# A change to a kernel

A Trainium2 kernel in raw Bass. Each change is traced through the code before it is run; then its result is given, and at the end why.

## The inputs

From the reference program:

~~~python
D_MODEL = 1024
BATCH = 1
SEQ = 512
DEPTH = 2
HEAD_DIM = 64
MIX_WIDTH = D_MODEL
ATT_Q_HEADS = (MIX_WIDTH // 2) // HEAD_DIM
ATT_KV_HEADS = 2
ATT_GROUP = ATT_Q_HEADS // ATT_KV_HEADS
ATT_WIDTH = ATT_Q_HEADS * HEAD_DIM
ATT_KV_WIDTH = ATT_KV_HEADS * HEAD_DIM
WINDOW = 128
BLOCK = 128
RWKV_HEADS = (MIX_WIDTH // 4) // HEAD_DIM
RWKV_WIDTH = RWKV_HEADS * HEAD_DIM
DECAY_LORA = 64
ICLR_LORA = 64
GATE_LORA = 128
RWKV_GN_EPS = 64e-5
CONV_WIDTH = MIX_WIDTH - ATT_WIDTH - RWKV_WIDTH
CONV_K = 3
ATT_PROJ_WIDTH = ATT_WIDTH + 2 * ATT_KV_WIDTH
RWKV_SIZES = (RWKV_WIDTH, RWKV_WIDTH, RWKV_WIDTH, DECAY_LORA, ICLR_LORA, GATE_LORA)
RWKV_PROJ_WIDTH = 3 * RWKV_WIDTH + DECAY_LORA + ICLR_LORA + GATE_LORA
CONV_PROJ_WIDTH = 3 * CONV_WIDTH
PROJ_WIDTH = ATT_PROJ_WIDTH + RWKV_PROJ_WIDTH + CONV_PROJ_WIDTH
D_FF = 2816
N_MOD = 9
EPS = 1e-6
DEPTH_2 = 1
DSA_PATTERNS = ((128, 1), (512, 4), (2048, 16))
DSA_GROUPS = 3
DSA_HEADS = 8
DSA_HEAD_DIM = 64
DSA_BLOCK = 128
def setup_inputs(seed=0):
    out = dict(first_inputs(seed))
    for name, value in second_inputs(seed + 1).items():
        if name != "x":
            out[name + "_2"] = value
    return out
def setup_inputs(seed=0):
    import zlib
    import numpy as np
    out = dict(_drawn_inputs(seed))
    spreads = {}
    factors = {'att_q_gain': 6.126,
     'att_k_gain': 6.606,
     'att_sinks': 3.67,
     'rwkv_w_w2': 8.0,
     'rwkv_a0': 3.192,
     'rwkv_a_w2': 3.246,
     'rwkv_gn_w': 3.021,
     'rwkv_gn_b': 8.0,
     'gdn_norm_w_2': 6.229,
     'w_up_a_2': 2.825}
    for name, (base, spread) in spreads.items():
        noise = np.random.default_rng([zlib.crc32(name.encode()), seed]).standard_normal(out[name].shape)
        drawn = base * np.exp(spread * noise) if base else spread * noise
        out[name] = jnp.asarray(drawn.astype(out[name].dtype))
    for name, factor in factors.items():
        out[name] = (out[name] * factor).astype(out[name].dtype)
    return out
~~~

## The kernel

This version passes the check below. Parts that the changes do not touch are left out, as marked.

~~~python
import math
from contextlib import ExitStack
import concourse.bass as bass
from concourse import mybir
F32 = mybir.dt.float32
F32R = mybir.dt.float32r
ALU = mybir.AluOpType
ACT = mybir.ActivationFunctionType
AX = mybir.AxisListType
P = 128
T = 512
D = 1024
# ... lines 13 to 16 left out
DEPTH = 2
# ... lines 18 to 46 left out
        self.per, self.pairs = per, pairs
# ... lines 48 to 50 left out
        self.low, self.up, self.more = low, up, more
# ... lines 52 to 62 left out
        self.eng, self.sem, self.n = eng, sem, 0
# ... lines 64 to 69 left out
HD = 64
NB = T // P
PAIRS = 4
# ... lines 73 to 75 left out
LEVELS = 5
S1, S2, O_BANK, E_BANK, LEVEL_BANK = 0, 1, 2, 3, 4
# ... lines 78 to 90 left out
VEC2_AT = {k: sum(list(VEC2.values())[:i]) for i, k in enumerate(VEC2)}
NVEC2 = sum(VEC2.values())
POOL_MIX = 12
MIX_ORDER = (4, 5, 0, 1, 2, 3, 6, 7, 8, 9, 10, 11, 12, 13, 14, 15, 16, 17, 18, 19)
ATT_SLOT = 7
# ... lines 96 to 101 stand in the diff
        for f in (2 * l, 2 * l + 1):
            if f % 2:
# ... lines 104 to 109 left out
    phases += [("gdn_in", 0, 6, WIDE), ("gdn_ba", 0, 1, KD * P), ("dsa_z", 0, 2, WIDE), ("gdn_z", 0, 2, WIDE)]
# ... lines 111 to 118 left out
    with ExitStack() as ctx:
        def sb(name, shape, dt=F32):
            return ctx.enter_context(nc.sbuf_tensor(name, shape, dt))
        def sem(name):
            return ctx.enter_context(nc.semaphore(name))
# ... lines 124 to 134 left out
        eps = sb("eps", [P, 1])
# ... lines 136 to 142 left out
        warm = sb("warm", [P, 1])
# ... lines 144 to 155 left out
        def tiles(name, first, count, shape=None, dt=F32):
            used[0] = first * T
            assert first + count <= TT, name
            return place(name, shape or [P, count, T], dt)
# ... lines 160 to 218 left out
        gd_conv_out = [tiles(name, at, 4) for name, at in (("gd_q", 20), ("gd_k", 24), ("gd_v", 40))]
        gd_q, gd_k, gd_v = gd_conv_out
        gd_kq = tiles("gd_kq", 12, 8, [P, 2, PAIRS, T])
        gd_rows = tiles("gd_rows", 32, 3, [P, 3, T])
        sel_head = tiles("sel_head", 44, 1, [P, 8, HD])
        sel_pair = tiles("sel_pair", 45, 1, [P, PAIRS, P])
# ... lines 225 to 231 stand in the diff
        gd_v1 = tiles("gd_v1", 33, 1, [P, 4, 2, HD])
        gd_e = tiles("gd_e", 34, 1, [P, 4, 2, HD])
# ... lines 234 to 247 left out
        def gz(j):
            slot = (start_of["gdn_z", 0] + j // 2) % 2
            return w_raw[:, slot, MERGE:WIDE] if j % 2 == 0 else spare[slot][:]
# ... lines 251 to 257 stand in the diff
        def v2(name, j=0, n=1):
            at = VEC2_AT[name] + j
            return vec2[:, at:at + n]
        ident = sb("ident", [P, P])
# ... lines 262 to 265 left out
        restart = sb("restart", [P, T])
# ... lines 267 to 286 left out
        ps = ctx.enter_context(nc.psum_tensor("ps", [P, 8, T], F32))
# ... lines 288 to 375 left out
        gd_e_ready = sem("gd_e_ready")
# ... lines 377 to 383 stand in the diff
        gd_normed = sem("gd_normed")
        gd_roots = sem("gd_roots")
        gd_rows_ready = sem("gd_rows_ready")
        gd_softplus = sem("gd_softplus")
# ... lines 388 to 399 stand in the diff
        gd_y_roots = sem("gd_y_roots")
# ... lines 401 to 405 left out
        dsa_mixed = sem("dsa_mixed")
# ... lines 407 to 413 left out
        dsa_weights_spread = sem("dsa_weights_spread")
        dsa_z_ready = sem("dsa_z_ready")
        ya_f_ready = sem("ya_f_ready")
# ... lines 417 to 430 left out
        act_evac = sem("act_evac")
        dve_evac = sem("dve_evac")
# ... lines 433 to 447 left out
        act_own = sem("act_own")
# ... lines 449 to 467 left out
        def masks4(which, n=4):
# ... lines 469 to 532 left out
        def _(pool):
# ... lines 534 to 595 left out
                def own(ins):
                    n[0] += 1
                    ins.then_inc(mix_pool_own, 1)
                    pool.wait_ge(mix_pool_own, POOL_MIX * l + n[0])
# ... lines 600 to 618 left out
            pool.memset(eps[:], EPS).then_inc(const_ready, 1)
            def second_pool(pool):
# ... lines 621 to 623 left out
                pool.wait_ge(act_evac, p0)
# ... lines 625 to 647 left out
                fill(sel_pair[:], 0.0)
                for first in (0, 32, 64):
                    select(sel_head[:], [[-1, 8], [0, HD]], -first, 1, ALU.not_equal, 1.0)
                    if first < 64:
# ... lines 652 to 657 stand in the diff
                    if s < NB - 1:
                        gd_e_pool(pool, s + 1)
# ... lines 660 to 672 left out
        def dve_ada_piece(dve, ws, piece):
            for t in range(2):
                col = 2 * piece + t
# ... lines 676 to 719 left out
        def norm_act(act, n, shift, last=False):
# ... lines 721 to 737 left out
        def norm_dve(dve, own, n, gain, scale, shift, rstd_done=False):
# ... lines 739 to 768 left out
        def split_dve(dve, piece, size):
            if size is None:
                return
            slot = piece[1]
            dve.wait_ge(w_hi_ready, piece[0] + 1)
            dve.tensor_tensor(w_lo[:, slot, 0:size], w_raw[:, slot, 0:size], w_hi[:, slot, 0:size].bitcast(F32),
                              ALU.subtract).then_inc(w_lo_ready, 1)
# ... lines 776 to 781 left out
        def pe_piece(pe, p, slot, K, tiles, x_hi, x_lo, ready, by_k=False, weights=None):
# ... lines 783 to 787 left out
            def products(t, k):
                if t == 0:
                    ready(k)
                col = (k * tiles + t) * P
                wh, wl = w_his[:, col:col + P], w_los[:, col:col + P]
                bank = main[slot][t]
# ... lines 794 to 807 left out
        def ffn_pe(pe, f):
            l = f // 2
            n = 3 * l + 2 * (f % 2)
            for half in range(2):
                p0 = start_of["up", (f, half)]
                def up(i, odd):
                    def ready(k):
                        if isinstance(i, int) and i == 0 and half == 0:
                            pe.wait_ge(hn_ready, n * KD + k + 1)
# ... lines 817 to 820 left out
                def down(i, odd):
                    def ready(k):
                        if k == 0:
                            pe.wait_ge(dve_evac, p1 - 1)
                        if k == HALF - 1:
                            pe.wait_ge(dve_evac, p1)
# ... lines 827 to 1040 left out
        def narrow_pe(pe, p, ready=None, tiles=2, by_k=False, guests=None):
            slot = p % 2
            pe.wait_ge(w_lo_ready, p + 1)
            def free(t):
                if t == 0:
                    pe.wait_ge(act_evac, p)
                else:
                    pe.wait_ge(dve_evac, p)
            def products(t, k):
                col = (k * tiles + t) * P
                wh, wl = w_hi[:, slot, col:col + P], w_lo[:, slot, col:col + P]
                pe.matmul(ps[:, t], wh, hn_hi[:, k], start=(k == 0), stop=False)
                pe.matmul(ps[:, t], wh, hn_lo[:, k], start=False, stop=False)
                last = pe.matmul(ps[:, t], wl, hn_hi[:, k], start=False, stop=(k == KD - 1))
                if k == KD - 1:
                    last.then_inc(first_done if t < tiles - 1 else piece_done, 1)
            if by_k:
                for t in range(tiles):
                    free(t)
                for k in range(KD):
                    if ready:
                        ready(k)
                    for t in range(tiles):
                        products(t, k)
                for t in range(tiles):
                    guests(t)
            else:
                for t in range(tiles):
                    free(t)
                    for k in range(KD):
                        products(t, k)
                    if guests:
                        guests(t)
# ... lines 1074 to 1077 left out
        def project_pe(pe, kind, at, n, first_wait=None, tiles=2, by_k=False):
            p0 = start_of[kind, at]
            def piece(i, odd):
                def ready(k):
                    if isinstance(i, int) and i == 0 and first_wait:
                        first_wait(k)
# ... lines 1084 to 1093 left out
        def project_act(act, kind, at, n, size, dest, group=None):
# ... lines 1095 to 1101 left out
        def project_dve(dve, kind, at, n, size, dest, group=None):
# ... lines 1103 to 1186 left out
        def dsa_rope_dve(dve, own, f, m):
# ... lines 1188 to 1195 left out
            dve.tensor_tensor(x, x, ds_t[:, m % 2], ALU.add).then_inc(dsa_roped, 1)
# ... lines 1197 to 1204 left out
        def dsa_turned_act(act, a, u):
# ... lines 1206 to 1209 left out
            act.activation(ds_p[:, 0:nk], ps[:, 4:4 + nk], ACT.Copy).then_inc(att_p_ready, 1)
        def dsa_out_act(act, a, u):
            n, pair, U = u // 2, u % 2, A0 + 8 * a + u
            act.wait_ge(att_pv, U + 1)
            act.activation(ds_q[a][:, 2 * pair:2 * pair + 2, n * P:(n + 1) * P], ps[:, 6, 0:256].rearrange("p (j t) -> p j t", j=2),
                           ACT.Copy).then_inc(att_out, 1)
        def dsa_v_act(act, f, m):
            R = 12 * f + m
            act.wait_ge(dsa_rotated, R + 1)
            act.activation(ds_v[f % 2][:, m - 8].rearrange("p n t -> p (n t)"), ps[:, 7], ACT.Copy).then_inc(dsa_turn_read, 1)
        def first_evac_act(act, p, dest, group=None, func=ACT.Copy):
            act.wait_ge(first_done, narrow_at(p) + 1)
            act.activation(unshuffle(dest, group), in_order(ps[:, 0], group), func).then_inc(act_evac, 1)
        def second_evac_dve(dve, p, dest, group=None):
            dve.wait_ge(piece_done, p + 1)
            dve.tensor_copy(unshuffle(dest, group), in_order(ps[:, 1], group)).then_inc(dve_evac, 1)
        def whole(p):
            return (p, p % 2), size_of(p)
        def square_sums_pe(pe):
            for half_ in range(4):
                pe.wait_ge(gd_squared, half_ + 1)
                for i in range(2):
                    j, first = 2 * (half_ % 2) + i, 64 if half_ < 2 else 32
                    at = SUM_COLS - first - 2 * j
# ... lines 1234 to 1239 stand in the diff
            group, h = part // 2, part % 2
            pe.wait_ge(dsa_weights, 1)
            if part >= 2:
                pe.wait_ge(dsa_mixed, part - 1)
            for i in range(2):
                last = pe.matmul(ps[:, mix_bank(part) + i], sel_mix[0:8, 2 * h + i], ds_max[0:8, group], start=True, stop=True)
            last.then_inc(dsa_weights_spread, 1)
        def second_pe(pe):
            nn = 3 * LAYERS * KD
            for f in range(4):
                p0 = start_of["dsa_in", f] if f < 3 else start_of["gdn_in", 0]
                for i in range(6):
                    first = f == 0 and i == 0
                    narrow_pe(pe, p0 + i, (lambda k: pe.wait_ge(hn_ready, nn + k + 1)) if first else None, by_k=first,
                              guests=lambda t: dsa_guests_pe(pe, f, 2 * i + t))
# ... lines 1255 to 1257 left out
            for which in range(2):
                for group in range(3):
                    for n in range(NB):
                        last = pe.matmul(ps[0:8, 2 + 3 * which + group, n * P:(n + 1) * P], ds_stat[:, group, which, n], ident[:],
                                         start=True, stop=True)
            last.then_inc(dsa_stat_turned, 1)
            pz, pg = start_of["dsa_z", 0], start_of["gdn_z", 0]
            narrow_pe(pe, pz)
# ... lines 1266 to 1305 stand in the diff
            def merge(i, odd, p0, y_hi, y_lo, y_ready=None):
                p, slot = p0 + i, (p0 + odd) % 2
                pe.wait_ge(w_lo_ready, p + 1)
                pe.wait_ge(act_evac, p - 1)
# ... lines 1310 to 1339 left out
            pe.wait_ge(act_evac, p - 1)
            pe.wait_ge(dve_evac, p - 1)
            for t in range(2):
                for k in range(KD):
                    col = (2 * k + t) * P
                    wh, wl = w_hi[:, slot, col:col + P], w_lo[:, slot, col:col + P]
                    bank = main[slot][t]
# ... lines 1347 to 1356 left out
        def second_act(act):
# ... lines 1358 to 1384 left out
            pz, pg, pm = start_of["dsa_z", 0], start_of["gdn_z", 0], start_of["merge", 0]
# ... lines 1386 to 1388 left out
            act.activation(gd_k[:], gd_k[:], ACT.Silu).then_inc(act_own, 1)
            split_act(act, *whole(pz))
            act.wait_ge(act_own, 1)
            for h in range(2):
                act.activation(gd_kq[:, 0, 2 * h:2 * h + 2], gd_kq[:, 1, 2 * h:2 * h + 2], ACT.Square).then_inc(gd_squared, 1)
# ... lines 1394 to 1397 left out
            act.activation(gd_rows[32:40, 2], ps[32:40, 0], ACT.Relu, bias=v2("dt")[32:40]).then_inc(act_evac, 1)
            act.wait_ge(act_evac, p + 1)
            act.activation(gd_rows[32:40, 1], gd_rows[32:40, 1], ACT.Exp, scale=-1.0).then_inc(act_own, 1)
            act.wait_ge(act_own, 2)
            act.activation(gd_rate[32:40], v2("a_log")[32:40], ACT.Exp)
            act.activation(gd_rows[32:40, 1], gd_rows[32:40, 1], ACT.Ln, bias=ones[32:40, 0:1]).then_inc(gd_softplus, 1)
            act.wait_ge(dsa_shifted, 1)
            act.activation(ds_max[0:8], ds_max[0:8], ACT.Exp).then_inc(dsa_exp_shifted, 1)
            split_act(act, *whole(pz + 1))
            for h in range(2):
                act.wait_ge(gd_sums, h + 1)
                act.activation(gd_kq[:, 0, 2 * h:2 * h + 2], gd_k[:, 2 * h:2 * h + 2], ACT.Square).then_inc(gd_squared, 1)
            first_evac_act(act, pz, ds_z[:, 0:1])
            split_act(act, *whole(pg))
# ... lines 1412 to 1422 stand in the diff
            first_evac_act(act, pg, gz(0).rearrange("p (a t) -> p a t", a=1), func=ACT.Silu)
            split_act(act, *whole(pm))
            first_evac_act(act, pg + 1, gz(2).rearrange("p (a t) -> p a t", a=1), func=ACT.Silu)
# ... lines 1426 to 1441 stand in the diff
            act.activation(gd_kq[:, 0], gd_y[:], ACT.Square).then_inc(gd_y_squared, 1)
            act.activation(ya_hi[:], ds_q[0][:], ACT.Copy).then_inc(ya_high, 1)
            for part in range(2):
                p0 = start_of["merge", part]
                def piece(i, odd):
                    s = (p0 + odd) % 2
                    split_act(act, *ahead(p0, KD, MERGE, i, odd))
                    if part == 0 and i == 0:
                        act.wait_ge(gd_y_sums, 1)
                        act.activation(gd_roots_y[:], ps[:, 4:8], ACT.Sqrt, bias=gd_eps[:], scale=1.0 / HD).then_inc(gd_y_roots, 1)
                    if part == 0 and 2 <= i < 6:
                        act.wait_ge(gd_y_ready, i - 1)
                        act.activation(yb_hi[:, i - 2], gd_y[:, i - 2], ACT.Copy).then_inc(yb_high, 1)
                    if part and i:
                        act.wait_ge(dve_evac, p0 + i)
                        act.activation(mg_hi[:, i - 1], mg[:, i - 1], ACT.Copy).then_inc(merged_hi, 1)
                    act.wait_ge(piece_done, p0 + i + 1)
                    act.wait_ge(dve_evac, p0 + i - 1)
                    act.activation(mg_g[:, s], main[s][0], ACT.Sigmoid).then_inc(act_evac, 1)
# ... lines 1461 to 1463 left out
            act.activation(mg_hi[:, KD - 1], mg[:, KD - 1], ACT.Copy).then_inc(merged_hi, 1)
            p0 = start_of["last", 0]
            def piece(i, odd):
# ... lines 1467 to 1479 left out
                act.activation(tmp[:, s], main[s][0], ACT.Copy).then_inc(act_evac, 1)
# ... lines 1481 to 1521 left out
        def second_dve(dve, own):
# ... lines 1523 to 1547 left out
            pz, pg, pm = start_of["dsa_z", 0], start_of["gdn_z", 0], start_of["merge", 0]
# ... lines 1549 to 1556 left out
            stat = lambda which, group: bank_order(ps[0:8, 2 + 3 * which + group], group)
# ... lines 1558 to 1561 left out
            for group in range(3):
                last = dve.tensor_tensor(nat(mx[:, group:group + 1], group), stat(0, group), nat(r[:, 3:4], group), ALU.subtract)
            last.then_inc(dsa_shifted, 1)
            split_dve(dve, *whole(pz + 1))
            dve.wait_ge(gd_softplus, 1)
# ... lines 1567 to 1573 stand in the diff
            own(last)
            own(dve.tensor_tensor(r[:, 3], r[:, 0], r[:, 1], ALU.add))
            own(dve.tensor_tensor(r[:, 3], r[:, 3], r[:, 2], ALU.add))
            own(dve.reciprocal(r[:, 3], r[:, 3]))
            dve.tensor_tensor(mx, mx, r[:, 3:4].broadcast_to([8, 3, T]), ALU.mult).then_inc(dsa_weights, 1)
            second_evac_dve(dve, pz, ds_z[:, 1:2])
            split_dve(dve, *whole(pg))
# ... lines 1581 to 1620 stand in the diff
            dve.wait_ge(ya_high, 1)
            dve.tensor_tensor(ya_lo[:], ds_q[0][:], ya_hi[:].bitcast(F32), ALU.subtract).then_inc(ya_ready, 1)
            for part in range(2):
                p0 = start_of["merge", part]
                if part:
                    dve.wait_ge(dve_evac, p0)
                def piece(i, odd):
                    s = (p0 + odd) % 2
                    split_dve(dve, *ahead(p0, KD, MERGE, i, odd))
                    if part == 0 and 1 <= i < 5:
                        j = i - 1
                        y = gd_y[:, j]
                        if j == 0:
                            dve.wait_ge(gd_y_roots, 1)
                            dve.wait_ge(act_own, 4)
                        own(dve.reciprocal(gd_roots_y[:, j], gd_roots_y[:, j]))
                        own(dve.scalar_tensor_tensor(y, y, v2("gdn_norm"), gd_roots_y[:, j], ALU.mult, ALU.mult))
                        dve.tensor_tensor(y, y, gz(j), ALU.mult).then_inc(gd_y_ready, 1)
                    if part == 0 and 3 <= i < 7:
                        dve.wait_ge(yb_high, i - 2)
                        dve.tensor_tensor(yb_lo[:, i - 3], gd_y[:, i - 3], yb_hi[:, i - 3].bitcast(F32), ALU.subtract).then_inc(yb_ready, 1)
                    dve.wait_ge(act_evac, p0 + i + 1)
# ... lines 1643 to 1645 left out
                    else:
                        dve.tensor_tensor(mg_g[:, s], mg_g[:, s], main[s][1], ALU.mult).then_inc(mg_step, 1)
                        dve.wait_ge(mg_step, i + 1)
                        dve.tensor_tensor(mj, mj, mg_g[:, s], ALU.add).then_inc(dve_evac, 1)
                        if i:
                            merged_low(i - 1)
                def merged_low(j):
                    dve.wait_ge(merged_hi, j + 1)
                    dve.tensor_tensor(mg_lo[:, j], mg[:, j], mg_hi[:, j].bitcast(F32), ALU.subtract).then_inc(merged, 1)
# ... lines 1655 to 1687 left out
        def mix_pe(pe, l):
            v = l + 1
            p0 = start_of["mix_in", (l, 0)]
            for i in range(MIX_TILES // 2):
                narrow_pe(pe, p0 + i, (lambda k: pe.wait_ge(hn_ready, (3 * l + 1) * KD + k + 1)) if i == 0 else None, by_k=i == 0,
                          guests=lambda t: att_guests_pe(pe, l, 2 * i + t))
# ... lines 1694 to 1716 left out
            def out_products(i, ks, ts=(0, 1)):
                slot = (p1 + i) % 2
                for t in ts:
                    bank = main[slot][t]
                    for k in ks:
                        col = (2 * k + t) * P
# ... lines 1723 to 1749 left out
                pe_piece(pe, p1 + i, (p1 + odd) % 2, KD, 2, hn_hi, hn_lo, lambda k: None,
                         weights=(out3_hi[:], out3_lo[:]) if i == 2 else None)
# ... lines 1752 to 1764 stand in the diff
                    return pe.matmul(ps[half(c), level_bank(2 * a + hp), at:at + HD], d.low[0][half(hp), j0 + j, tok],
                                     d.low[1][half(hp), j0 + j, tok], start=True, stop=True)
                def up(hp, j, c):
                    tok = slice(n * P + HD * c, n * P + HD * c + HD)
                    at = 256 * j + HD
                    return pe.matmul(ps[half(c), level_bank(2 * a + hp), at:at + 2 * HD], d.up[0][half(hp), j0 + j, tok],
                                     d.up[1][half(hp), :, j0 + j, tok], start=True, stop=True)
                def more(hp, j, c):
                    tok = slice(n * P + HD * c, n * P + HD * c + HD)
                    at = 256 * j + 3 * HD
                    return pe.matmul(ps[half(c), level_bank(2 * a + hp), at:at + HD], d.more[0][half(hp), j0 + j, tok],
                                     d.more[1][half(hp), 0, j0 + j, tok], start=True, stop=True)
                jc = [(j, c) for j in range(2) for c in range(2)]
                if d.more:
                    for j, c in jc:
                        read_more(pe, d, s, a, 0, j, c)
                        up(1, j, c)
                    for j, c in jc:
                        up(0, j, c)
                        low(1, j, c)
                    for j, c in jc:
                        low(0, j, c)
                        more(1, j, c)
                    for j, c in jc:
                        last = more(0, j, c)
                else:
                    for j, c in jc:
                        for hp in range(2):
                            up(hp, j, c)
                    for j, c in jc:
                        for hp in range(2):
                            last = low(hp, j, c)
                last.then_inc(delta_mats, 1)
        def read_more(pe, d, s, a, hp, j, c):
            n, j0 = d.block(s, a)
            tok = slice(n * P + HD * c, n * P + HD * c + HD)
# ... lines 1801 to 1885 left out
        def w1_act(act, d, s):
            G = d.group + s
            act.wait_ge(delta_w1_summed, G + 1)
            act.activation(d.w1[:, G % 2].rearrange("p a h j t -> p (a h j t)"), ps[:, E_BANK], ACT.Copy,
                           scale=-1.0).then_inc(delta_w1_ready, 1)
        def read_pe(pe, d, s, i):
            n, c = d.place(s, i)
            C = d.chunk + d.per * s + i
            tok = slice(n * P + HD * c, n * P + HD * c + HD)
# ... lines 1895 to 1907 left out
        def solve_pe(pe, d, s, i):
# ... lines 1909 to 1911 left out
            for j in range(d.pairs):
                a, jj = d.head(i, j)
                for hp in range(2):
                    bank, at = d.u_from(hp, j)
# ... lines 1916 to 1959 left out
        def u_act(act, d, s, i):
# ... lines 1961 to 1963 left out
            src = ps[half(c), S2, 256:512] if d.pairs == 2 else ps[half(c), S1:S1 + 2, 256:512]
            dst = d.u[half(c)].rearrange("p h j t -> p (h j t)" if d.pairs == 2 else "p h j t -> p h (j t)")
# ... lines 1966 to 2066 left out
        def spread_pe(pe, s):
            if s:
                pe.wait_ge(gd_e_logs, s)
            for q in range(4):
                for j in range(2):
                    for c in range(2):
                        at = (2 * q + j) * HD
                        tok = slice(s * P + HD * c, s * P + HD * c + HD)
                        last = pe.matmul(ps[half(c), E_BANK, at:at + HD], sel_head[32:40, 2 * (2 * (q // 2) + j) + q % 2],
                                         gd_rows[32:40, 0, tok], start=True, stop=True)
            last.then_inc(gd_log_spread, 1)
        def gd_e_act(act, s):
            act.wait_ge(gd_log_spread, s + 1)
            if s:
                act.wait_ge(delta_start, 2 * (gdu.group + s))
            for q in range(4):
                for j in range(2):
                    at = (2 * q + j) * HD
                    hd = 2 * (2 * (q // 2) + j) + q % 2
                    last = act.activation(gd_e[:, q, j], ps[:, E_BANK, at:at + HD], ACT.Abs, bias=gd_neglog[:, s, hd:hd + 1])
            last.then_inc(gd_e_logs, 1)
            act.wait_ge(gd_e_logs, s + 1)
            act.activation(gd_e[:], gd_e[:], ACT.Exp, scale=-1.0).then_inc(gd_e_ready, 1)
        def gd_masks_dve(dve, s):
# ... lines 2091 to 2093 left out
            for a in range(2):
# ... lines 2095 to 2098 left out
                dve.tensor_tensor(um, raw[:, :, HD:3 * HD].rearrange("p h (w t) -> p h w t", w=2),
                                  heads4(gd_ei[:], a).unsqueeze(2).broadcast_to([P, 4, 2, HD]), ALU.mult).then_inc(delta_ub, 1)
# ... lines 2101 to 2104 left out
                dve.wait_ge(delta_masked, 2 * G + a + 1)
                xy = xy.rearrange("p q j w t -> p (q j w) t")
# ... lines 2107 to 2119 stand in the diff
                solve_pe(pe, d, s, 0)
                level_v_pe(pe, d, s + 1, 0)
# ... lines 2122 to 2127 stand in the diff
                read_pe(pe, d, s, 1)
                level_v_pe(pe, d, s + 1, 2)
# ... lines 2130 to 2136 left out
            for i in range(2):
                read_pe(pe, d, NB - 1, i)
                solve_pe(pe, d, NB - 1, i)
# ... lines 2140 to 2148 stand in the diff
                    gd_e_act(act, 1)
            for s in range(NB - 1):
# ... lines 2151 to 2153 left out
                if s < NB - 2:
                    gd_e_act(act, s + 2)
# ... lines 2156 to 2162 left out
                out_act(act, d, NB - 1, i)
        def gd_delta_dve(dve, own):
# ... lines 2165 to 2173 stand in the diff
                level_dve(dve, d, s + 1, 1)
                rhs_dve(dve, own, d, s, 1)
# ... lines 2176 to 2182 left out
        def mix_act(act, l):
# ... lines 2184 to 2188 left out
            def exps(u):
# ... lines 2190 to 2192 left out
                for i in range(4):
                    g, j = i // 2, 2 * pair + i % 2
                    act.activation(att_s[:, pair, i, 0:wide], att_s[:, pair, i, 0:wide], ACT.Exp, bias=att_nm[:, pair, i:i + 1],
                                   scale=att_rq[:, u // 2, j, g:g + 1], accum_out=att_den[:, pair, i:i + 1])
                act.activation(att_es[:, pair], att_dd[:, pair], ACT.Exp).then_inc(att_exp, 1)
            def turned(u):
# ... lines 2199 to 2202 left out
                act.activation(att_p[:, 0:nk], ps[:, 4:4 + nk], ACT.Copy).then_inc(att_p_ready, 1)
            def out(u):
                n, pair, U = u // 2, u % 2, 8 * l + u
                act.wait_ge(att_pv, U + 1)
                act.activation(proj[:, 2 * pair:2 * pair + 2, n * P:(n + 1) * P], ps[:, 6, 0:256].rearrange("p (j t) -> p j t", j=2),
                               ACT.Copy).then_inc(att_out, 1)
            for at in range(MIX_TILES):
# ... lines 2210 to 2231 left out
                if at == ATT_SLOT + 1:
                    act.wait_ge(qk_sums, 2 * l + 2)
                    act.activation(att_rq[:].rearrange("p n j g -> p (n j g)"), ps[:, 7, 0:8 * NB], ACT.Sqrt, bias=eps[:],
                                   scale=1.0 / HD).then_inc(qk_roots, 1)
# ... lines 2236 to 2286 left out
            act.activation(head_roots[:].rearrange("p j n h -> p (j n h)"), ps[:, 6, 0:4 * NB], ACT.Sqrt, bias=gn_eps[:],
                           scale=1.0 / HD).then_inc(gn_roots, 1)
# ... lines 2289 to 2510 left out
    columns = np.array(q + list(range(len(q), MIX_TILES * P)))
    conv = len(q) + 2 * P + 8 * P
    for at, tile in enumerate((2, 4, 3, 5, 0, 1)):
# ... lines 2514 to 2522 left out
    col = lambda v, n: v.reshape(DEPTH, n, P).transpose(2, 0, 1)
    parts = {
        "mu": col(g["rwkv_mu"], 8), "w0": col(g["rwkv_w0"], 2), "a0": col(g["rwkv_a0"], 2),
        "k_k": col(g["rwkv_k_k"], 2), "k_a": col(g["rwkv_k_a"], 2), "r_k": col(g["rwkv_r_k"], 2),
        "gn_w": col(g["rwkv_gn_w"], 2), "gn_b": col(g["rwkv_gn_b"], 2), "conv": col(g["conv_w"], 6),
        "q_gain": np.concatenate([g["att_q_gain"].T] * 2)[:, :, None],
        "k_gain": np.concatenate([g["att_k_gain"].T] * 2)[:, :, None],
# ... lines 2530 to 2537 left out
    col = lambda v, n: v.reshape(n, P).T
# ... lines 2539 to 2547 left out
    both = np.stack([np.cos(ang), np.sin(ang)], 1).astype(f32)
# ... lines 2549 to 2552 left out
    ends = np.cumsum([0, 9 * 512, 512, 3 * 512, 512, 8, 8, D, D])
    dsa, dsa_z, gdn, gdn_z, b, a, gate_a, gate_b = [w[:, x:y] for x, y in zip(ends, ends[1:])]
# ... lines 2555 to 2610 left out
        def piece(at, i, ap=aps[name]):
# ... lines 2612 to 2617 left out
~~~

## The check

Each version is built for the chip and then run in the instruction-level simulator with its race detector on. The run must end, and the outputs must be finite and agree with the reference within bounds. A version can fail by a data race, a semaphore race, a deadlock, NaN or inf, wrong values, a read of memory that it has not written, or a refusal by the build. The simulator fills memory that was never written with NaN and refuses most reads of bytes that still belong to an earlier tile.

## Change 1, to the kernel above

~~~diff
--- before.py
+++ after.py
@@ -96,6 +96,8 @@
 SUM_COLS = 72
 RECURRENT = (4, 5)
 OTHERS = (0, 1, 2, 3, 6, 7)
+GD_ITEMS = (("values", 0), ("values", 1), ("values", 2), ("values", 3), ("decays", 0), ("keys", 0), ("keys", 1), ("decays", 1),
+            ("keys", 2), ("keys", 3), ("decays", 2), ("decays", 3))
 def program(nc, w, out):
     phases = []
     for l in range(LAYERS):
@@ -225,7 +227,7 @@
         gd_kbg = tiles("gd_kbg", 4, 4)
         gd_qd = tiles("gd_qd", 8, 4)
         gd_y = gd_qd
-        gd_kd = tiles("gd_kd", 28, 4)
+        gd_more = tiles("gd_more", 39, 1)
         gd_kt = tiles("gd_kt", 20, 4, [P, PAIRS, NB, P])
         gd_vt = tiles("gd_vt", 35, 4, [P, PAIRS, NB, P])
         gd_um = tiles("gd_um", 28, 4, [P, 2, 4, 2, 2, HD])
@@ -251,7 +253,7 @@
         vec2 = sb("vec2", [P, NVEC2])
         gd_neglog = sb("gd_neglog", [P, NB, 8])
         gd_decay = sb("gd_decay", [P, PAIRS, 2 * NB])
-        gd_ends = sb("gd_ends", [P, PAIRS * 2 * NB])
+        gd_cols = sb("gd_cols", [P, 2, NB, 8])
         pool_mark = sb("pool_mark", [P, 1])
         gd_rate = sb("gd_rate", [P, 1])
         ds_stat = sb("ds_stat", [P, 3, 2, NB, 8])
@@ -377,7 +379,6 @@
         gd_e_logs = sem("gd_e_logs")
         gd_e_masked = sem("gd_e_masked")
         gd_exp_log = sem("gd_exp_log")
-        gd_exp_to_end = sem("gd_exp_to_end")
         gd_log_ready = sem("gd_log_ready")
         gd_log_spread = sem("gd_log_spread")
         gd_log_turned = sem("gd_log_turned")
@@ -388,12 +389,8 @@
         gd_spread = sem("gd_spread")
         gd_k_normed = sem("gd_k_normed")
         gd_k_rooted = sem("gd_k_rooted")
-        gd_spread_read = sem("gd_spread_read")
         gd_squared = sem("gd_squared")
         gd_sums = sem("gd_sums")
-        gd_taken_ready = sem("gd_taken_ready")
-        gd_to_end = sem("gd_to_end")
-        gd_tokens_a = sem("gd_tokens_a")
         gd_tokens_b = sem("gd_tokens_b")
         gd_turned = sem("gd_turned")
         gd_y_ready = sem("gd_y_ready")
@@ -652,6 +649,7 @@
                         select(sel_pair[:].rearrange("p j (h i) -> p j h i", h=2), [[-2, PAIRS], [-1, 2], [0, HD]], -first, 1,
                                ALU.not_equal, 1.0)
                 pool.memset(pool_mark[:], 0.0).then_inc(masks_ready, 1)
+                pool.wait_ge(dsa_weights_spread, 6)
                 gd_e_pool(pool, 0)
                 for s in range(NB):
                     delta_pool(pool, gdu, s)
@@ -1234,6 +1232,64 @@
                     last = pe.matmul(ps[0:SUM_COLS, 2], sel_sum[:, at:at + SUM_COLS], gd_kq[:, 0, j], start=(half_ == 0 and i == 0),
                                      stop=(half_ == 3 and i == 1))
                 last.then_inc(gd_sums, 1)
+        def gd_columns_pe(pe):
+            pe.wait_ge(gd_rows_ready, 1)
+            pe.wait_ge(gd_roots, 1)
+            sources = ((gd_rows[0:8, 0], 0), (gd_more[32:40, 0], 32), (gd_rows[32:40, 0], 32))
+            for which, (row, at) in enumerate(sources):
+                for n in range(NB):
+                    col = 32 * which + 8 * n
+                    last = pe.matmul(ps[:, 2, col:col + 8], row[:, n * P:(n + 1) * P], ident[at:at + 8, at:at + 8], start=True, stop=True)
+            last.then_inc(gd_log_turned, 1)
+        def gd_key_spreads_pe(pe):
+            pe.wait_ge(gd_k_rooted, 1)
+            pe.wait_ge(gd_log_ready, 1)
+            pe.wait_ge(gd_e_logs, 1)
+            for h in range(2):
+                if h:
+                    pe.wait_ge(dsa_mixed, 5)
+                for i in range(2):
+                    last = pe.matmul(ps[:, 2 + 2 * h + i], sel_pair[32:40, 2 * h + i], gd_rows[32:40, 1], start=True, stop=True)
+                last.then_inc(gd_spread, 1)
+            for h in range(2):
+                if h:
+                    pe.wait_ge(gd_k_normed, 1)
+                else:
+                    pe.wait_ge(dsa_mixed, 6)
+                for i in range(2):
+                    last = pe.matmul(ps[:, (2 if h else 6) + i], sel_pair[0:8, 2 * h + i], gd_rows[0:8, 0], start=True, stop=True)
+                last.then_inc(gd_spread, 1)
+        def gd_item_bank(it):
+            return E_BANK if it == len(GD_ITEMS) - 1 else it % 3
+        def gd_item_pe(pe, it):
+            kind, n = GD_ITEMS[it]
+            bank = gd_item_bank(it)
+            if it >= 3 and bank != E_BANK:
+                pe.wait_ge(gd_tokens_b, it - 2)
+            for b in range(NB):
+                dst = ps[:, bank, b * P:(b + 1) * P]
+                if kind == "decays":
+                    last = pe.matmul(dst, sel_pair[32:40, b], restart[32:40, n * P:(n + 1) * P], start=True, stop=True)
+                else:
+                    src = gd_q if kind == "values" else gd_k
+                    last = pe.transpose(dst, src[:, n, b * P:(b + 1) * P], ident[:])
+            last.then_inc(gd_turned, 1)
+        def gd_item_dve(dve, own, it):
+            kind, n = GD_ITEMS[it]
+            bank = gd_item_bank(it)
+            dve.wait_ge(gd_turned, it + 1)
+            if kind == "decays":
+                tok = slice(n * P, (n + 1) * P)
+                src = ps[:, bank].rearrange("p (j t) -> p j t", t=P)
+                own(dve.tensor_copy(gd_decay[:, :, 2 * n:2 * n + 2], src.rearrange("p j (c i) -> p j c i", i=HD)[:, :, :, HD - 1]))
+                dve.tensor_tensor(gd_kbg[:, :, tok], gd_kq[:, 0, :, tok], src, ALU.mult)
+                dve.tensor_tensor(gd_qd[:, :, tok], gd_kq[:, 1, :, tok], src, ALU.mult).then_inc(gd_tokens_b, 1)
+            else:
+                dest, which = (gd_vt, 0) if kind == "values" else (gd_kt, 1)
+                by_head = lambda ap: ap.rearrange("p n (h t) -> p n h t", h=2)
+                dve.tensor_tensor(by_head(dest[:, n]), by_head(ps[:, bank].rearrange("p (n t) -> p n t", t=P)),
+                                  gd_cols[:, which, :, 2 * n:2 * n + 2].unsqueeze(3).broadcast_to([P, NB, 2, HD]),
+                                  ALU.mult).then_inc(gd_tokens_b, 1)
         def mix_bank(part):
             return 4 + 2 * (part % 2)
         def mix_spread_pe(pe, part):
@@ -1266,40 +1322,17 @@
             pe.wait_ge(dsa_shifted, 1)
             pe.wait_ge(masks_ready, 4)
             square_sums_pe(pe)
-            narrow_pe(pe, pz + 1)
-            mix_spread_pe(pe, 0)
-            mix_spread_pe(pe, 1)
-            narrow_pe(pe, pg, guests=lambda t: mix_spread_pe(pe, 2 + t))
-            narrow_pe(pe, pg + 1, guests=lambda t: mix_spread_pe(pe, 4 + t))
-            end = pg + 2
-            pe.wait_ge(act_evac, end)
-            pe.wait_ge(dve_evac, end)
-            pe.wait_ge(gd_k_rooted, 1)
-            for j in range(4):
-                last = pe.matmul(ps[:, j], sel_pair[32:40, j], gd_rows[32:40, 2], start=True, stop=True)
-            last.then_inc(gd_spread, 1)
-            pe.wait_ge(dsa_mixed, 6)
-            pe.wait_ge(gd_rows_ready, 1)
-            for j in range(4):
-                last = pe.matmul(ps[:, 4 + j], sel_pair[0:8, j], gd_rows[0:8, 0], start=True, stop=True)
-            last.then_inc(gd_spread, 1)
-            pe.wait_ge(gd_k_normed, 1)
-            for j in range(4):
-                last = pe.matmul(ps[:, j], sel_pair[32:40, j], gd_rows[32:40, 0], start=True, stop=True)
-            last.then_inc(gd_spread, 1)
-            pe.wait_ge(gd_spread_read, 1)
-            for n in range(NB):
-                last = pe.matmul(ps[:, 0, 8 * n:8 * n + 8], gd_rows[32:40, 0, n * P:(n + 1) * P], ident[32:40, 32:40], start=True, stop=True)
-            last.then_inc(gd_log_turned, 1)
-            pe.wait_ge(gd_taken_ready, 1)
-            pe.wait_ge(gd_log_ready, 1)
-            for j in range(4):
-                for n in range(NB):
-                    pe.transpose(ps[:, 4 + j, n * P:(n + 1) * P], gd_v[:, j, n * P:(n + 1) * P], ident[:])
-                    last = pe.transpose(ps[:, j, n * P:(n + 1) * P], gd_kd[:, j, n * P:(n + 1) * P], ident[:])
-            last.then_inc(gd_turned, 1)
-            pe.wait_ge(gd_tokens_a, 1)
-            pe.wait_ge(gd_tokens_b, 1)
+            def spread_parts(parts):
+                for part in parts:
+                    mix_spread_pe(pe, part)
+            def key_factors():
+                spread_parts((5,))
+                gd_key_spreads_pe(pe)
+            narrow_pe(pe, pz + 1, guests=lambda t: None if t else spread_parts((0, 1)))
+            gd_columns_pe(pe)
+            spread_pe(pe, 0)
+            narrow_pe(pe, pg, guests=lambda t: spread_parts((4,) if t else (2, 3)))
+            narrow_pe(pe, pg + 1, guests=lambda t: None if t else key_factors())
             gd_delta_pe(pe)
             pe.wait_ge(delta_o_ready, OUTS)
             pe.wait_ge(delta_state, STATES)
@@ -1412,11 +1445,18 @@
             act.wait_ge(gd_sums, 4)
             act.activation(gd_rows[64:72, 0], ps[64:72, 2], ACT.Copy, scale=HD * HD * EPS)
             act.wait_ge(gd_rows_ready, 1)
-            act.activation(gd_rows[32:40, 2], ps[32:40, 2], ACT.Sqrt, bias=eps[32:40]).then_inc(gd_roots, 1)
+            act.activation(restart[32:40], gd_rows[32:40, 0], ACT.Exp)
+            act.activation(gd_more[32:40, 0], gd_more[32:40, 0], ACT.Exp)
+            act.activation(gd_rows[32:40, 1], ps[32:40, 2], ACT.Sqrt, bias=eps[32:40]).then_inc(gd_roots, 1)
             first_evac_act(act, pz + 1, ds_z[:, 2:3])
             split_act(act, *whole(pg + 1))
+            act.wait_ge(gd_log_turned, 1)
+            act.activation(gd_cols[:].rearrange("p w n h -> p (w n h)"), ps[:, 2, 0:16 * NB], ACT.Copy)
+            act.activation(gd_neglog[:].rearrange("p n h -> p (n h)"), ps[:, 2, 16 * NB:24 * NB], ACT.Copy, scale=-1.0).then_inc(gd_log_ready, 1)
+            act.wait_ge(gd_log_ready, 1)
+            gd_e_act(act, 0)
             act.wait_ge(gd_conv, 4 * 6)
-            act.activation(gd_v[:], gd_v[:], ACT.Silu).then_inc(act_own, 1)
+            act.activation(gd_q[:], gd_v[:], ACT.Silu).then_inc(act_own, 1)
             act.wait_ge(dve_evac, pz + 2)
             act.wait_ge(act_evac, pz + 2)
             act.activation(ds_z[:], ds_z[:], ACT.Silu).then_inc(dsa_z_ready, 1)
@@ -1426,16 +1466,7 @@
             act.wait_ge(dve_evac, pg + 2)
             act.activation(gz(1), gz(1), ACT.Silu)
             act.activation(gz(3), gz(3), ACT.Silu).then_inc(act_own, 1)
-            act.wait_ge(gd_spread, 3)
-            act.wait_ge(ya_f_ready, 1)
-            act.activation(gd_kd[:], ps[:, 0:4], ACT.Copy)
-            act.activation(gd_qd[:], ps[:, 0:4], ACT.Exp).then_inc(gd_exp_log, 1)
-            act.wait_ge(gd_to_end, 1)
-            act.activation(gd_kd[:], gd_kd[:], ACT.Exp).then_inc(gd_exp_to_end, 1)
-            act.wait_ge(gd_log_turned, 1)
-            act.activation(gd_neglog[:].rearrange("p n h -> p (n h)"), ps[:, 0, 0:8 * NB], ACT.Copy, scale=-1.0).then_inc(gd_log_ready, 1)
-            act.wait_ge(gd_turned, 1)
-            act.activation(gd_vt[:].rearrange("p a b c -> p a (b c)"), ps[:, 4:8], ACT.Copy).then_inc(gd_tokens_a, 1)
+            act.activation(warm[:], eps[:], ACT.Exp)
             gd_delta_act(act)
             act.wait_ge(delta_state, STATES)
             act.wait_ge(delta_o_ready, OUTS)
@@ -1567,7 +1598,10 @@
             g_rows = gd_rows[32:40]
             own(dve.tensor_tensor(g_rows[:, 1], g_rows[:, 1], g_rows[:, 2], ALU.add))
             own(dve.tensor_scalar(g_rows[:, 1], g_rows[:, 1], gd_rate[32:40], -1.0, ALU.mult, ALU.mult))
-            dve.tensor_tensor_scan(g_rows[:, 0], restart[32:40], g_rows[:, 1], 0.0, ALU.mult, ALU.add).then_inc(gd_rows_ready, 1)
+            own(dve.tensor_tensor_scan(g_rows[:, 0], restart[32:40], g_rows[:, 1], 0.0, ALU.mult, ALU.add))
+            logs = g_rows[:, 0].rearrange("p (c i) -> p c i", i=HD)
+            dve.tensor_tensor(gd_more[32:40, 0].rearrange("p (c i) -> p c i", i=HD), logs[:, :, HD - 1:HD].broadcast_to([8, 2 * NB, HD]),
+                              logs, ALU.subtract).then_inc(gd_rows_ready, 1)
             dve.wait_ge(dsa_exp_shifted, 1)
             for group in range(3):
                 last = dve.tensor_tensor(nat(r[:, group:group + 1], group), stat(1, group), nat(mx[:, group:group + 1], group), ALU.mult)
@@ -1581,40 +1615,30 @@
             mix_dve_part(dve, own, 0)
             mix_dve_part(dve, own, 1)
             dve.wait_ge(gd_roots, 1)
-            dve.reciprocal(g_rows[:, 2], g_rows[:, 2]).then_inc(gd_k_rooted, 1)
+            dve.reciprocal(g_rows[:, 1], g_rows[:, 1]).then_inc(gd_k_rooted, 1)
             second_evac_dve(dve, pz + 1, ds_z[:, 3:4])
             split_dve(dve, *whole(pg + 1))
             mix_dve_part(dve, own, 2)
             mix_dve_part(dve, own, 3)
             second_evac_dve(dve, pg, gz(1).rearrange("p (a t) -> p a t", a=1))
-            split_dve(dve, *whole(pm))
             mix_dve_part(dve, own, 4)
             mix_dve_part(dve, own, 5)
-            second_evac_dve(dve, pg + 1, gz(3).rearrange("p (a t) -> p a t", a=1))
+            for b in range(2):
+                k = gd_k[:, 2 * b:2 * b + 2]
+                dve.wait_ge(gd_spread, b + 1)
+                dve.tensor_tensor(k, k, ps[:, 2 + 2 * b:4 + 2 * b], ALU.mult).then_inc(gd_k_normed, 1)
+            for b in range(2):
+                at = 2 if b else 6
+                dve.wait_ge(gd_spread, b + 3)
+                dve.wait_ge(gd_k_normed, b + 1)
+                dve.tensor_tensor(gd_kq[:, 0, 2 * b:2 * b + 2], gd_k[:, 2 * b:2 * b + 2], ps[:, at:at + 2], ALU.mult).then_inc(gd_normed, 1)
+            split_dve(dve, *whole(pm))
             dve.wait_ge(dsa_z_ready, 1)
             dve.tensor_tensor(ds_q[0][:], ds_q[0][:], ds_z[:], ALU.mult).then_inc(ya_f_ready, 1)
-            dve.wait_ge(gd_spread, 1)
-            dve.tensor_tensor(gd_k[:], gd_k[:], ps[:, 0:4], ALU.mult).then_inc(gd_k_normed, 1)
-            dve.wait_ge(gd_k_normed, 1)
-            dve.wait_ge(gd_spread, 2)
-            own(dve.tensor_tensor(gd_kq[:, 0], gd_k[:], ps[:, 4:8], ALU.mult))
-            dve.wait_ge(act_own, 3)
-            dve.tensor_tensor(gd_v[:], gd_v[:], ps[:, 4:8], ALU.mult).then_inc(gd_normed, 1)
-            dve.wait_ge(gd_exp_log, 1)
-            ends = gd_kd[:].rearrange("p j (c i) -> p (j c) i", i=HD)
-            own(dve.tensor_copy(gd_decay[:], gd_qd[:].rearrange("p j (c i) -> p j c i", i=HD)[:, :, :, HD - 1]))
-            dve.tensor_copy(gd_ends[:], ends[:, :, HD - 1]).then_inc(gd_spread_read, 1)
-            dve.wait_ge(gd_spread_read, 1)
-            dve.tensor_tensor(ends, gd_ends[:].unsqueeze(2).broadcast_to([P, 32, HD]), ends, ALU.subtract).then_inc(gd_to_end, 1)
-            own(dve.tensor_tensor(gd_kbg[:], gd_kq[:, 0], gd_qd[:], ALU.mult))
-            own(dve.tensor_tensor(gd_qd[:], gd_kq[:, 1], gd_qd[:], ALU.mult))
-            dve.wait_ge(gd_exp_to_end, 1)
-            dve.tensor_tensor(gd_kd[:], gd_k[:], gd_kd[:], ALU.mult).then_inc(gd_taken_ready, 1)
-            dve.wait_ge(gd_turned, 1)
-            dve.tensor_copy(gd_kt[:].rearrange("p a b c -> p a (b c)"), ps[:, 0:4]).then_inc(gd_tokens_b, 1)
             own(dve.memset(state_p[:], 0.0))
             dve.memset(state[:], 0.0).then_inc(delta_state, 1)
-            dve.wait_ge(gd_tokens_a, 1)
+            second_evac_dve(dve, pg + 1, gz(3).rearrange("p (a t) -> p a t", a=1))
+            dve.wait_ge(act_own, 3)
             gd_delta_dve(dve, own)
             dve.wait_ge(delta_o_ready, OUTS)
             dve.wait_ge(delta_state, STATES)
@@ -1752,13 +1776,15 @@
             for i in range(2, KD // 2):
                 out_piece(i, i % 2)
             norm_sums(pe, 3 * l + 2)
-        def mats_pe(pe, d, s):
+        def mats_pe(pe, d, s, ready=None):
             G = d.group + s
             pe.wait_ge(delta_xy_ready, 4 * LEVELS * G)
             if d.more:
                 pe.wait_ge(delta_w1_ready, G)
             for a in range(2):
                 n, j0 = d.block(s, a)
+                if ready:
+                    ready(a)
                 def low(hp, j, c):
                     tok = slice(n * P + HD * c, n * P + HD * c + HD)
                     at = 256 * j
@@ -2107,13 +2133,23 @@
                 dve.tensor_tensor(xy, xy, masks4(EYE, 8), ALU.add).then_inc(delta_start, 1)
         def gd_delta_pe(pe):
             d = gdu
-            spread_pe(pe, 0)
-            mats_pe(pe, d, 0)
+            mats_pe(pe, d, 0, lambda a: pe.wait_ge(gd_normed, a + 1))
+            end = start_of["gdn_z", 0] + 2
+            pe.wait_ge(act_evac, end)
+            pe.wait_ge(dve_evac, end)
+            pe.wait_ge(act_own, 3)
+            for it in range(3):
+                gd_item_pe(pe, it)
             for m in range(LEVELS):
                 level_v_pe(pe, d, 0, m)
                 if m == 1:
                     spread_pe(pe, 1)
+                if m == LEVELS - 1:
+                    pe.wait_ge(gd_e_logs, 2)
+                for it in ((3, 4), (5, 6), (7, 8), (9, 10), (11,))[m]:
+                    gd_item_pe(pe, it)
                 level_x_pe(pe, d, 0, m)
+            pe.wait_ge(gd_tokens_b, len(GD_ITEMS) - 1)
             for s in range(NB - 1):
                 read_pe(pe, d, s, 0)
                 mats_pe(pe, d, s + 1)
@@ -2122,6 +2158,8 @@
                 update_pe(pe, d, s, 0)
                 level_x_pe(pe, d, s + 1, 0)
                 level_v_pe(pe, d, s + 1, 1)
+                if s == 0:
+                    pe.wait_ge(gd_tokens_b, len(GD_ITEMS))
                 if s < NB - 2:
                     spread_pe(pe, s + 2)
                 level_x_pe(pe, d, s + 1, 1)
@@ -2140,9 +2178,6 @@
                 update_pe(pe, d, NB - 1, i)
         def gd_delta_act(act):
             d = gdu
-            act.wait_ge(gd_log_ready, 1)
-            act.wait_ge(gd_turned, 1)
-            gd_e_act(act, 0)
             for m in range(LEVELS):
                 level_act(act, d, 0, m)
                 if m == 1:
@@ -2165,9 +2200,13 @@
             d = gdu
             gd_masks_dve(dve, 0)
             for m in range(LEVELS):
+                for it in ((0, 1), (2, 3), (4, 5), (6, 7), (8, 9, 10))[m]:
+                    gd_item_dve(dve, own, it)
                 level_dve(dve, d, 0, m)
             for s in range(NB - 1):
                 rhs_dve(dve, own, d, s, 0)
+                if s == 0:
+                    gd_item_dve(dve, own, len(GD_ITEMS) - 1)
                 gd_masks_dve(dve, s + 1)
                 state_dve(dve, d, s, 0)
                 level_dve(dve, d, s + 1, 0)
~~~

### Trace

1. The hunks in order.
 - `GD_ITEMS`: 12 items, four each of values, decays and keys.
 - `gd_kd` (slots 28-31) goes; `gd_more` (slot 39, one tile) comes.
 - `gd_ends` goes; `gd_cols` [P,2,NB,8] comes (256 B against 128 B per partition).
 - Six semaphores go: `gd_exp_to_end`, `gd_spread_read`, `gd_taken_ready`, `gd_to_end`, `gd_tokens_a`; `gd_exp_log` stays declared, so five in fact.
 - Pool waits for `dsa_weights_spread` 6 before `gd_e_pool(0)`.
 - New PE/DVE helpers: columns (bank 2), key spreads (banks 2-7), items (banks 0-2, last one 3).
 - `second_pe`: spreads become guests of the narrow products.
 - `second_act`: exponentials on 8 rows, `gd_e_act(0)` early, Silu of `gd_v` into `gd_q`.
 - `second_dve`: `gd_more`, roots in row 1, key norms by halves, later evacuation of pg+1.
 - `mats_pe` gains `ready`; `gd_delta_*` interleave the items with the levels.

2. Rows. `gd_rows` covers slots 32-34, so `gd_e` (34) aliases row 2 and `gd_v1` (33) row 1. Does the early `gd_e_act(0)` overwrite a live row 2? Its last read is `g_rows[:, 1] + g_rows[:, 2]`, ahead of `gd_rows_ready`. ACT reaches `gd_e` only after `gd_log_turned`, for which PE waited on `gd_rows_ready`. The roots now go to row 1, whose old contents the scan has consumed before that same semaphore. Row 1 is read by the key spreads, which precede all delta work. No overlap.

3. `gd_more` and `restart`. DVE writes `gd_more[32:40,0]` from `logs` after `own` on the scan; views are [8,8,64], with partition start 32 on both inputs. ACT takes the exponentials of `restart` and `gd_more` after `gd_rows_ready`, then increments `gd_roots` with the Sqrt. ScalarE is a strict FIFO by the Trainium skill's PSUM page, and both Exps precede the incrementing instruction. `gd_columns_pe` waits for `gd_rows_ready` and `gd_roots`. The scan has finished with `restart` by then. Slot 39 lies between `gd_vt` (35-38) and `gd_v` (40-43); any other tile there is in left-out lines.

4. Columns. col = 32·which + 8n: which 0 gives 0-31, 1 gives 32-63, 2 gives 64-95. ACT copies 0:64 to `gd_cols` and 64:96 negated to `gd_neglog`. Operand starts match (0 with `ident[0:8,0:8]`, 32 with `ident[32:40,32:40]`). Bank 2 held the square sums, read up to the Sqrt, which `gd_roots` covers. The bias read of `gd_neglog` waits for `gd_log_ready`. Closed.

5. Narrow products and guests: is there a cycle? In pz+1, guest 0 issues parts 0 and 1, needing `dsa_weights`, which DVE gives before evacuating pz; t=1 then waits for `dve_evac` pz+1, which needs nothing from this piece. DVE mixes 0 and 1, waits for `gd_roots` (ACT gives it from `gd_sums` and `gd_rows_ready`), and evacuates pz+1. In pg, parts 2 and 3 need `dsa_mixed` 1 and 2, and part 4 needs 3; DVE mixes 2 after evacuating pz+1 and splitting pg+1. ACT's split pg+1 comes before its wait for `gd_log_turned`, and PE issues the columns and `spread_pe(0)` straight after pz+1. In pg+1, free(0) needs `act_evac` pg+1, i.e. ACT past `gd_e_act(0)`, the Silu and `ds_z`; the last waits for `dve_evac` pz+2 and for ACT's own `act_evac` pz+2. Guest 0 then needs `dsa_mixed` 4, 5, 6 and `gd_k_normed` 1. DVE evacuates pg (its `piece_done` was incremented before guest 1), mixes 4 and 5, and multiplies. No cycle.

6. DVE afterwards waits: split pm (ACT splits pm after evacuating pg), `dsa_z_ready` (before that), then evacuates pg+1 once PE's t=1 is done. t=1 needs only `dve_evac` pg+1. ACT's `dve_evac` pg+2 wait follows. `act_own`: k Silu 1, Exp 2, v Silu 3, gz 4, so DVE's and PE's wait for 3 means v, and the later wait for 4 agrees.

7. Key-spread banks. Spread 1 takes banks 2,3 after `gd_log_ready` and `gd_e_logs` 1, the last ACT reads of those. Spread 2 takes 4,5 after `dsa_mixed` 5 (part 4). Spread 3 takes 6,7 after `dsa_mixed` 6 (part 5). Spread 4 rewrites 2,3 after `gd_k_normed` 1, which is DVE's read of them. DVE reads 2:4, 4:6, 6:8, 2:4 against `gd_spread` 1, 2, 3, 4. All match.

8. `mats_pe(0)`: a=0 writes banks 4,5 at `gd_normed` 1. DVE's read of 4,5 (k half 1) came earlier in its order than the increment. a=1 writes 6,7 at `gd_normed` 2, past the read of 6,7. If block a uses pairs 2a and 2a+1, as two-pair loops and `j0` indicate, the halves of `gd_kq[:,0]` agree with the count.

9. Silu into `gd_q`: `gd_q` and `gd_kt` share slots 20-23. Could keys overwrite unread values? Keys are items 5, 6, 8, 9; DVE writes `gd_kt` only after `gd_turned` 6, when values 0-3 have all been transposed. The raw q is needed until `gd_kq[:,1]` exists; ACT squared that earlier in its own order. PE's wait for `act_own` 3 covers the Silu.

10. Items by hand. PE issues 0,1,2 into banks 0,1,2 after `act_evac`/`dve_evac` end (banks 0,1) and `gd_normed` 2 (bank 2).
 - m=0: PE 3, 4 wait for tokens 1, 2; DVE does 0, 1 before level 0.
 - m=1: PE 5, 6 wait for 3, 4; DVE does 2, 3, whose turns exist.
 - m=2: PE 7, 8 wait for 5, 6; DVE does 4, 5.
 - m=3: PE 9, 10 wait for 7, 8; DVE does 6, 7.
 - m=4: PE 11 in bank 3 waits for `gd_e_logs` 2; DVE does 8, 9, 10.
 `gd_e_act(1)` needs `gd_log_spread` 2, issued in m=1, and `delta_start`, incremented in `gd_masks_dve(0)`. No cycle.

11. Bank reuse. `read_pe` takes banks 0-2 after tokens 11, so items 8, 9, 10 are read. Bank 3: `spread_pe(1)` follows `gd_normed` 2; item 11 follows ACT's read; `spread_pe(2)` follows tokens 12. DVE runs item 11 after `rhs_dve(0,0)`, which PE's first `read_pe` feeds, and PE waits for 12 only later. Level matrices start at `LEVEL_BANK` 4.

12. Item values. A value/key bank holds tokens by [block, channel]; `dest[:, n]` is [P,NB,P], split into 2 heads, and `gd_cols[:, which, :, 2n:2n+2]` matches `sel_pair`'s head 2j+h. Scaling after transposing equals the old beta and exp(end − log) factors. Decays: `sel_pair[32:40,b]` by exp(log) gives pair b for block n; `gd_decay[:, :, 2n:2n+2]` takes both chunk ends. Each DVE multiply has one PSUM input; `own` covers `gd_decay`, and PE's tokens wait followed by a read covers `gd_vt` for `rhs_dve`. Item 11 serves n=3 only.

13. Pool: `gd_e_pool(0)` now runs before `ya_f`. Its gate, `dsa_weights_spread` 6, follows PE's wait for `act_evac` pg+1, so it also follows ACT's read of `gd_v`. What else its destination aliases is in left-out lines. `gd_kbg`, `gd_qd`, `gd_um` and `gd_vt` are written by DVE after its own `ya_f` and the `own` wait on the memset of `state_p` behind it, replacing ACT's removed `ya_f_ready` wait.

14. Weighing. No printed line fails. The riskiest new access is the reuse of banks 2-7 by key spreads and `mats_pe(0)`, closed in banks 4-7 by `pe.wait_ge(gd_normed, a + 1)` and the `dsa_mixed` waits and in banks 2,3 by `gd_log_ready`, `gd_e_logs` and `gd_k_normed`; the `gd_kt`-over-`gd_q` write is closed by `gd_turned`. What remains is unseen aliasing of slot 39 and of the pool's destination, which would show as a race or as a refused read. The forecast is a pass.

Verdict before the run: it passes the check (chance of passing: 77 in 100).

### Result

The version failed with a data race.

~~~text
PsumBankConflict: PSUM bank conflict (core 0): PE WRITE(ps) and the earlier PE WRITE(ps) both use PSUM bank 2, partitions 0-31, and nothing orders them: the earlier instruction is PE instruction #11634 and engine PE is only synchronized with PE instructions through #11578. PSUM collision: two Tensor Engine matmuls from different row tiles (stationary operands at SBUF partitions 0 and 32, tiling mode 32x128) write the same PSUM bank quadrant (partitions 0-127 and 0-127) without ordering. The PE array runs different row tiles of one tiling mode concurrently; on trn2 this is NRT error 1004 (PSUM_COLLISION) at 4 or more fp32 columns per matmul and silently wrong sums at 1-2 columns.
Prior Instruction I-11872 :  PE Matmult out=[dt.float32@ps_set+1048:[[4096, 128], [1, 8]]] in=[dt.float32@ident_set:[[128, 8], [1, 8]], dt.float32@gd_rows_114_set+384:[[1536, 8], [1, 128]]] start_tensor_calc=True stop_tensor_calc=True tile_size=(32, 128) tile_position=(0, 0) 
Current Instruction I-11873 :  PE Matmult out=[dt.float32@ps_set+1056:[[4096, 128], [1, 8]]] in=[dt.float32@ident_set+4128:[[128, 8], [1, 8]], dt.float32@gd_more_119_set+16384:[[512, 8], [1, 128]]] start_tensor_calc=True stop_tensor_calc=True tile_size=(32, 128) tile_position=(32, 0) 
~~~

## Trying a fix

In `gd_columns_pe`, bank 2 starts at element 1024. Prior write I-11872 goes to 1048, column 24: `which` 0, n = 3, operands from partition 0. I-11873 goes to 1056, column 32: `which` 1, n = 0, operands from partition 32 (`ident` +4128 = 32·128 + 32). These are row tiles 0 and 32 of one tiling mode in one bank; queue order does not keep them apart. The change's three-source loop set this off: the old code turned only rows 32:40. Step 4 overlooked it. The repair must make PE wait for the first source's last matmul before starting the second. An extra `gd_log_turned` increment supplies that without another bank or copy; ACT must then count to 2. The key spreads already have `gd_log_ready`, `dsa_mixed` and `gd_k_normed` waits between row tiles.

~~~diff
--- before.py
+++ after.py
@@ -1238,4 +1238,7 @@
             sources = ((gd_rows[0:8, 0], 0), (gd_more[32:40, 0], 32), (gd_rows[32:40, 0], 32))
             for which, (row, at) in enumerate(sources):
+                if which == 1:
+                    last.then_inc(gd_log_turned, 1)
+                    pe.wait_ge(gd_log_turned, 1)
                 for n in range(NB):
                     col = 32 * which + 8 * n
@@ -1451,5 +1454,5 @@
             first_evac_act(act, pz + 1, ds_z[:, 2:3])
             split_act(act, *whole(pg + 1))
-            act.wait_ge(gd_log_turned, 1)
+            act.wait_ge(gd_log_turned, 2)
             act.activation(gd_cols[:].rearrange("p w n h -> p (w n h)"), ps[:, 2, 0:16 * NB], ACT.Copy)
             act.activation(gd_neglog[:].rearrange("p n h -> p (n h)"), ps[:, 2, 16 * NB:24 * NB], ACT.Copy, scale=-1.0).then_inc(gd_log_ready, 1)
~~~

The wait puts every `which` 0 matmul before the first from partition 32; `which` 1 and 2 share a row tile. PE's second increment follows its own wait, and ACT reads bank 2 only at count 2, so neither count races. No storage is added. The remaining risk is a fault hidden behind this one, likely aliasing of slot 39 or the pool's destination in left-out lines; the printed waits make a pass likely. Chance of passing: 80 in 100.

The patched version passed the check.

The pass confirms that the row-tile conflict is gone and that no other fault shows in the simulator; the patched version was not run on a chip. The patch cures the fault. In the forecast, "ACT reads bank 2 only at count 2" is false: ACT reads it earlier in the Copy of `ps[64:72, 2]` and the Sqrt of `ps[32:40, 2]`. Its hidden-fault worry was a guess at left-out lines. "The repair must make PE wait" is too strict: row tiles that write different banks do not collide, so a bank free at that point would also have done.

## Why change 1 failed

By the Trainium skill's PSUM page, TensorE writes from different row tiles may not touch one bank and quadrant at once; disjoint columns do not help. Before the change, only rows 32:40 were turned, into bank 0, all on one row tile. An increment on a matmul fires at its completion, so it can order the groups.

A chip would show the fault too: that page measured error 1004 at four or more columns.

The trace in hindsight. Step 4 went wrong. It noted the very starts, "Operand starts match (0 with `ident[0:8,0:8]`, 32 with `ident[32:40,32:40]`)", checked legality and ACT's reads of bank 2, and wrote "Closed". It never asked what keeps the two groups of matmuls apart inside PE. The `sources` tuple with offsets 0, 32, 32 and the fixed bank index 2 showed that the question was due.

Step 7 did not ask the same question of spreads 1 and 4, which write banks 2 and 3 from `sel_pair[32:40, ...]` and then `sel_pair[0:8, ...]`. Those are ordered: spread 4 waits for `gd_k_normed` 1, which DVE gives after `gd_spread` 1.

Step 3 says that ACT takes the exponential of `restart`; the line takes that of `gd_rows[32:40, 0]` and writes it into `restart`. Step 1 first counts six semaphores removed and corrects itself to five, with `gd_exp_log` kept; the five listed are right. Step 14's "No printed line fails" was false: it looked for the remaining risk in unseen aliasing, although the fault was in printed lines. The patched version passed with the slot and the pool's destination unchanged.

To carry over. When a change issues small-contraction matmuls of one tiling mode into one PSUM bank and quadrant, read the start partition of each stationary operand; if it changes between row tiles, look for an explicit drain or a PE wait that can pass only after the earlier matmul has completed, directly or through another engine, since disjoint columns and queue order do not suffice.
